# A change to a kernel

A Trainium2 kernel in raw Bass. Each change is traced through the code before it is run; then its result is given, and at the end why.

## The inputs

From the reference program:

~~~python
D_MODEL = 1024
BATCH = 1
SEQ = 256
DEPTH = 2
HEAD_DIM = 64
A_HEADS = 8
B_HEADS = 4
C_HEADS = 4
A_WIDTH = A_HEADS * HEAD_DIM
B_WIDTH = B_HEADS * HEAD_DIM
C_WIDTH = C_HEADS * HEAD_DIM
MIX_WIDTH = A_WIDTH + B_WIDTH + C_WIDTH
MOBA_BLOCK = 256
MOBA_TOPK = 3
MOBA_QCHUNK = 128
RET_CHUNK = 256
MLSTM_CHUNK = 128
PAD_MULT = 256
CONV_K = 4
RMS_EPS = 1e-6
HEAD_NORM_EPS = 1e-5
ROPE_BASE = 10000.0
SPLIT_SIZES = [A_WIDTH] * 4 + [B_WIDTH] * 4 + [C_WIDTH] * 5 + [C_HEADS, C_HEADS]
N_IN = sum(SPLIT_SIZES)
DEPTH_2 = 1
GRID_W = 64
D_MIX = D_MODEL
N_Q_HEADS = 8
N_KV_HEADS = 2
GQA_GROUP = N_Q_HEADS // N_KV_HEADS
ATTN_W = N_Q_HEADS * HEAD_DIM
KV_W = N_KV_HEADS * HEAD_DIM
LRU_W = D_MIX - ATTN_W
LRU_BLOCKS = 8
LRU_BW = LRU_W // LRU_BLOCKS
LRU_C = 8.0
CONV_W = 4
CONV_PAD_L = 2
ROPE_THETA = 10000.0
ROPE_HALF = HEAD_DIM // 2
Q_BLOCK = 128
N_EXPERTS = 32
TOP_K = 4
D_FF = D_MODEL
SWIGLU_ALPHA = 1.702
SWIGLU_LIMIT = 7.0
MOE_BLOCK = 256
NORM_EPS = 1e-5
def setup_inputs(seed=0):
    out = dict(first_inputs(seed))
    for name, value in second_inputs(seed + 1).items():
        if name != "x":
            out[name + "_2"] = value
    return out
def setup_inputs(seed=0):
    import zlib
    import numpy as np
    out = dict(_drawn_inputs(seed))
    spreads = {}
    factors = {'b_gate_2': 8.0, 'b_up_2': 24.172, 'b_down_2': 8.0}
    for name, (base, spread) in spreads.items():
        noise = np.random.default_rng([zlib.crc32(name.encode()), seed]).standard_normal(out[name].shape)
        drawn = base * np.exp(spread * noise) if base else spread * noise
        out[name] = __import__('jax').numpy.asarray(drawn.astype(out[name].dtype))
    for name, factor in factors.items():
        out[name] = (out[name] * factor).astype(out[name].dtype)
    return out
~~~

## The kernel

This version passes the check below. Parts that the changes do not touch are left out, as marked.

~~~python
from contextlib import ExitStack
import numpy as np
import concourse.bass as bass
from concourse import mybir
F32 = mybir.dt.float32
I32 = mybir.dt.int32
U32 = mybir.dt.uint32
ALU = mybir.AluOpType
ACT = mybir.ActivationFunctionType
AX = mybir.AxisListType.X
P = 128
D = 1024
S = 256
TC = S // P
KC = D // P
HD = 64
DEPTH = 2
A_HEADS, B_HEADS, C_HEADS = 8, 4, 4
LRU = 512
LC = LRU // P
Q_HEADS, KV_HEADS = 8, 2
E = 32
TOPK = 4
T = 32
Q = P // T
QD = D // Q
SLOTS = 6
SLOT = 4096
CAUSAL = 3 * P
LRU_C, SWIGLU_ALPHA, SWIGLU_LIMIT = 8.0, 1.702, 7.0
RMS_EPS, HEAD_EPS, NORM_EPS = 1e-6, 1e-5, 1e-5
SCALE = HD ** -0.5
IN_GROUPS = [(4096, 264), (3072, 512), (0, 512), (512, 512), (3584, 512),
             (1024, 512), (1536, 512), (2048, 512), (2560, 512)]
LAYER_TURNS = 12
IN2_GROUPS = [(768, 512), (512, 256), (0, 512), (1280, 512)]
BLOCK2_TURNS = 6
GATE_UP_LOADS = [(w, h) for h in range(2) for w in ("w_gate_2", "w_up_2")]
DOWN_LOADS = [("w_down_2", h) for h in range(2)]
EXPERT_TURNS = len(GATE_UP_LOADS) + len(DOWN_LOADS)
TR_L, PJ_L, SC_L = 16, 18, 27
ARG_L, RES_L, POW_L = 8, 11, 3
OUT_L = 4
PJ_0, OUT_0 = 5, 2
STEPS_L = 107
A_STEPS = 3
HIDDEN = 2 * (S // T) - 1
RING = 9
RING_EXPERTS = 3
MAX_BLOCKS = 64
TABLE = MAX_BLOCKS + S // T
# ... lines 52 to 56 left out
N_ROWS = DEPTH * N_ROWS1 + 68
N_ROW_LOADS, N_PARAM_LOADS = 3, 9 + 6
def shape_constants():
# ... lines 60 to 94 left out
    t["hid_at"] = np.tile(((np.arange(MAX_BLOCKS) + HIDDEN - 1) % HIDDEN * QD).astype(f), (P, 1))
    t["slot_iota"] = np.tile(np.arange(T, dtype=f), (P, Q))
    t["iota64"] = np.tile(np.arange(TABLE, dtype=f), (P, 1))
    t["filled"] = np.tile(np.concatenate([[-1.0], T * np.arange(1, S // T)]).astype(f), (P, 1))
# ... lines 99 to 104 left out
def build(nc, ins, out):
    consts_at = ins["consts_at"]
    ctx = ExitStack()
    with ctx:
        def sb(name, shape, dt=F32):
            return ctx.enter_context(nc.sbuf_tensor(name, shape, dt))
        def sem(name):
            return ctx.enter_context(nc.semaphore(name))
        ring = sb("ring", [P, SLOTS + 2, SLOT])
        def before(slot, at, shape):
            n = int(np.prod(shape))
            a = ring[:, SLOTS + slot, at:at + n]
            dims = "abc"[:len(shape)]
            return a.rearrange(f"p ({' '.join(dims)}) -> p {' '.join(dims)}", **dict(zip(dims, shape)))
        const = sb("const", [P, ins["consts"].shape[1]])
        def K(name):
            a, n = consts_at[name]
            return const[:, a:a + n]
        ident, ones = K("ident"), K("ones")
        x_mem = sb("x_mem", [P, TC * D + 6 * CAUSAL + 8 * S + C_HEADS * CAUSAL])
# ... lines 125 to 149 left out
        vgB = before(0, 2048, (TC, 512))
        agT = before(0, 0, (4, S))
        eg = before(0, 1024, (4, S))
        eB = before(0, 3072, (TC, 256))
        qkA = mem1[:, :].rearrange("p (c s) -> p c s", c=8)
        rawC = mem2[:, :].rearrange("p (c s) -> p c s", c=4)
        rawB = mem2[:, 0:4 * S].rearrange("p (c s) -> p c s", c=4)
        rotB = mem3[:, 0:4 * S].rearrange("p (c s) -> p c s", c=4)
        qkC = mem3[:, 4 * S:].rearrange("p (c s) -> p c s", c=4)
        wC = mem4[:, :].rearrange("p (h n) -> p h n", h=C_HEADS)
        sB = wC
        prob = mem5[:, 0:4 * CAUSAL].rearrange("p (h n) -> p h n", h=4)
        probT = mem5[:, 4 * CAUSAL:].rearrange("p (h n) -> p h n", h=2)
        rw = mem5[0:C_HEADS, :].rearrange("p (r n) -> p r n", r=9)
        xn_flat = xn[:, :, :].rearrange("p c d -> p (c d)")
        yBC = xn_flat[:, 0:512].rearrange("p (g d) -> p g d", d=HD)
        tmp = xn_flat[:, 512:1024].rearrange("p (g d) -> p g d", d=HD)
        eC = xn_flat[:, 1024:2048].rearrange("p (c n) -> p c n", c=TC)
        def four(a):
            return a.rearrange("p (c s) -> p c s", c=4)
        free_at = consts_at["swap"][0]
        lraw = mem2[:, :].rearrange("p (c s) -> p c s", c=4)
        xc, sq2 = four(mem3[:, 0:4 * S]), four(mem3[:, 4 * S:8 * S])
        flat2 = lambda a: a[:, :, :].rearrange("p c n -> p (c n)")
        gate = [[four(mem1[:, 0:4 * S]), four(mem1[:, 4 * S:8 * S])], [four(flat2(vA)), four(flat2(vgB))]]
        decay2 = [agT, eg]
        gel = four(xn_flat[:, 0:4 * S])
        lru_w = mem5[:, 0:2048].rearrange("p (u n) -> p u n", u=16)
        p2 = mem5[:, 0:2048].rearrange("p (h n) -> p h n", h=4)
        qk = mem4[:, 0:1280].rearrange("p (c h d) -> p c h d", c=TC, h=Q_HEADS + KV_HEADS)
        v2 = vC[:, :, :, :].rearrange("p c h d -> p (c h d)")[:, 0:2 * P].rearrange("p (c n) -> p c n", c=TC)
        rot1 = xn_flat[:, 1024:1664].rearrange("p (h d) -> p h d", d=HD)
        rot2 = mem2[:, 0:640].rearrange("p (h d) -> p h d", d=HD)
        qkT = const[:, free_at:free_at + 5 * S].rearrange("p (c s) -> p c s", c=5)
        pT2 = const[:, free_at + 5 * S:free_at + 9 * S].rearrange("p (j n) -> p j n", j=2)
        ao = four(xn_flat[:, 4 * S:8 * S])
        sqL, sqA = gate[1][1], sq2
        neg2, sum2, half_b = small[:, 80:88], small[:, 88:96], small[:, 192:208]
        def score_banks(pair):
            return PJ[0:2] if pair == 1 else SC
        def lam(i):
            return small[:, 136 + 8 * i:144 + 8 * i]
        top_at = sb("top_at", [P, TC, 8], U32)
        n_blocks, n_first = sb("n_blocks", [P, E], I32), sb("n_first", [P, E], I32)
# ... lines 194 to 196 left out
        def piece(*shape):
            n = int(np.prod(shape))
            a = mem2[:, at[0]:at[0] + n]
            at[0] += n
            return a if len(shape) == 1 else a.rearrange("p (c n) -> p c n", c=shape[0])
# ... lines 202 to 228 left out
        bank = [ctx.enter_context(nc.psum_tensor(f"bank{i}", [P, 512], F32)) for i in range(8)]
        PJ, TR, SC = bank[0:4], bank[4:6], bank[6:8]
        LB = [bank[6], bank[7], bank[4], bank[5]]
        OUT = [bank[2], bank[3], bank[6], bank[7]]
        GB, UB, YB, XGB = bank[0], bank[1], bank[4], bank[5]
        HTB, XTB = YB[:, 0:QD], YB[:, QD:2 * QD]
        x_in, consts_in = [sem(f"x_in{c}") for c in range(TC)], sem("consts_in")
        rows_in = sem("rows_in")
        ident_in = sem("ident_in")
        params_in, roww_in = sem("params_in"), sem("roww_in")
        w_in_slot = [sem(f"w_in_slot{i}") for i in range(SLOTS + 2)]
        expert_in = [sem(f"expert_in{i}") for i in range(RING)]
        half_used, down_used = sem("half_used"), sem("down_used")
        banks_clear = sem("banks_clear")
        load_begun = sem("load_begun")
        x_ready = sem("x_ready")
        xn_ready = sem("xn_ready")
        xw_ready = sem("xw_ready")
        tr_ready, tr_used = sem("tr_ready"), sem("tr_used")
        pj_ready, pj_used = sem("pj_ready"), sem("pj_used")
        sc_ready, sc_used = sem("sc_ready"), sem("sc_used")
        out_ready = sem("out_ready")
        act_arg, act_res = sem("act_arg"), sem("act_res")
        pow_arg, pow_res = sem("pow_arg"), sem("pow_res")
        probs_ready = sem("probs_ready")
        qkC_ready, rotB_ready = sem("qkC_ready"), sem("rotB_ready")
        yC_ready, yB_ready = sem("yC_ready"), sem("yB_ready")
        fills = sem("fills")
        dve_step = sem("dve_step")
        xc_ready, lru_w_in, lru_w_zero = sem("xc_ready"), sem("lru_w_in"), sem("lru_w_zero")
        qk_ready, lru_ready, y2_ready = sem("qk_ready"), sem("lru_ready"), sem("y2_ready")
        bias_in, bdown_in, wr_in = sem("bias_in"), sem("bdown_in"), sem("wr_in")
        mask_ready, gates_ready, count_ready = sem("mask_ready"), sem("gates_ready"), sem("count_ready")
        tables_ready, first_ready = sem("tables_ready"), sem("first_ready")
        out_done = sem("out_done")
        ex = {n: sem("ex_" + n) for n in
              ("sel", "xs", "xs_out", "xt", "xt_out", "g", "uc", "gc", "eg", "h", "ht", "ht_out", "hs", "y", "y_out", "sum", "added",
               "selg", "gt", "gt_out", "bsel", "out")}
        class Steps:
            def __init__(self, eng, s, base=0):
                self.eng, self.s, self.base, self.n = eng, s, base, 0
            def go(self, i):
                i.then_inc(self.s, 1)
                self.n += 1
            def wait(self):
                self.eng.wait_ge(self.s, self.base + self.n)
            def do(self, i):
                self.go(i)
                self.wait()
        param_loads = []
        def param(dst, src):
            param_loads.append((dst, src))
# ... lines 281 to 304 left out
            def load(slot, dst, src):
                sp.dma_start(dst, src).then_inc(w_in_slot[slot], 16)
            def load_cols(slot, w, c0, n):
                load(slot, ring[:, slot, 0:KC * n].rearrange("p (k n) -> p k n", n=n),
                     w[:, c0:c0 + n].rearrange("(k p) n -> p k n", p=P))
            def slot_free(turn, l):
                if turn >= SLOTS:
                    sp.wait_ge(pj_ready, l * PJ_L + (PJ_0 + 2 * (turn - SLOTS + 1)))
                elif turn in (3, 4):
                    sp.wait_ge(out_ready, l * OUT_L + (OUT_0 - 4 + turn))
                else:
                    sp.wait_ge(pj_ready, l * PJ_L + [1, 3, 5, 0, 0, 1][turn])
                sp.sem_inc(load_begun, 1)
# ... lines 318 to 338 left out
            def load_turn(e, at, n):
                name, h = (GATE_UP_LOADS + DOWN_LOADS)[at]
                src = ins[name][0, e, 512 * h:512 * (h + 1), :]
                sp.dma_start(weight_slot[n % RING], src.rearrange("a (p c) n -> p (a c n)", p=P)).then_inc(expert_in[n % RING], 16)
            def load_of(n):
                if n < 4:
                    return 0, n
                if n >= E * EXPERT_TURNS - 2:
                    return E - 1, n - E * EXPERT_TURNS + EXPERT_TURNS
                e, at = divmod(n - 4, EXPERT_TURNS)
                return (e + 1, at) if at < 4 else (e, at)
            def free_before_experts(n):
                if n < 4:
                    sp.wait_ge(pj_ready, PJ_0 + DEPTH * PJ_L + [2, 4, 6, 16][n])
                elif n < 6:
                    sp.wait_ge(out_ready, OUT_0 + OUT_L * DEPTH + n)
                elif n == 6:
                    sp.wait_ge(x_ready, 2 * DEPTH + 6)
                elif n == 7:
                    sp.wait_ge(out_ready, OUT_0 + OUT_L * DEPTH + 6)
                else:
                    sp.wait_ge(xn_ready, DEPTH + 2)
                    sp.wait_ge(out_ready, OUT_0 + OUT_L * DEPTH + 7)
# ... lines 362 to 396 left out
        def _(pool):
            def load(dst, src, s):
                pool.dma_start(dst, src).then_inc(s, 16)
            pool.memset(vC[:, :, :, HD:HD + 1], 1.0).then_inc(fills, 1)
            minus_half = small[:, 224:256]
            pool.memset(minus_half, -0.5).then_inc(fills, 1)
            load(wr[:, :, :], ins["w_router_2"][0].rearrange("(k p) n -> p k n", p=P), wr_in)
            load(roww[:, :], ins["final_norm_w"].partition_broadcast(P), roww_in)
            def power(n, count):
                pool.wait_ge(pow_arg, count)
                pool.tensor_tensor(small[:, 32:32 + n], small[:, 0:n], minus_half[:, 0:n], ALU.pow).then_inc(pow_res, 1)
            pool.wait_ge(fills, 2)
            with pool.Fori(0, DEPTH) as l:
                for i, n in enumerate((2, 8, 8)):
                    power(n, l * POW_L + (i + 1))
            base_pow = DEPTH * POW_L
            pow_count = [base_pow]
            def power2(n):
                pow_count[0] += 1
                power(n, pow_count[0])
            pool.wait_ge(sc_ready, DEPTH * SC_L)
            pool.memset(lru_w[:, :, :], 0.0).then_inc(lru_w_zero, 1)
            power2(4)
            pool.wait_ge(x_ready, 2 * DEPTH + 4)
            load(roww[:, :], ins["norm2_g_2"][0].partition_broadcast(P), roww_in)
            power2(20)
            power2(4)
            pool.wait_ge(x_ready, 2 * DEPTH + 6)
            load(bias[0:E, :], ins["b_gate_2"][0], bias_in)
            load(bias[E:2 * E, :], ins["b_up_2"][0], bias_in)
            load(bdown[:, :], ins["b_down_2"][0], bdown_in)
            power2(2)
            pool.wait_ge(xn_ready, DEPTH + 2)
            load(roww[:, :], ins["final_g_2"].partition_broadcast(P), roww_in)
            def next_hidden(j):
                at = pool.value_load(hid_at[0:1, bass.ds(j + 1, 1)], min_val=0, max_val=(HIDDEN - 1) * QD)
                pool.wait_ge(ex["ht_out"], j + 3)
                pool.wait_ge(ex["y"], j + 1)
                pool.tensor_copy(hT_sb, hT_all[:, bass.ds(at, QD)]).then_inc(ex["hs"], 1)
            pool.wait_ge(count_ready, 5)
            blocks = pool.value_load(n_total[0:1, 0:1], min_val=E, max_val=MAX_BLOCKS - 1)
            with pool.Fori(0, blocks) as j:
                next_hidden(j)
            power2(2)
        @block.scalar
        def _(act):
            A = nc.scalar.activation
            act.dma_start(x[:, 1, :], ins["x"][0, P:2 * P, :]).then_inc(x_in[1], 16)
            for dst, src in row_loads:
                act.dma_start(dst, src).then_inc(rows_in, 16)
            act.wait_ge(fills, 2)
            A(small[:, 255:256], small[:, 224:225], ACT.Square)
            def squares(s, ready, src, unread, at=64):
                for c in range(TC):
                    act.wait_ge(s, ready + (c + 1))
                    i = A(unread[:, c, :], src[:, c, :], ACT.Square, accum_out=small[:, at + c:at + 1 + c])
                i.then_inc(act_res, 1)
            with act.Fori(0, DEPTH) as l:
                def unit(u):
                    act.wait_ge(pj_ready, l * PJ_L + (PJ_0 + u + 1))
                    return PJ[u % 4]
                def used(i):
                    i.then_inc(pj_used, 1)
                def arg(n):
                    act.wait_ge(act_arg, l * ARG_L + n)
                def result(i):
                    i.then_inc(act_res, 1)
                def softmax_exp(pair):
                    arg(5 + pair)
                    for h in (2 * pair, 2 * pair + 1):
                        for j, (a, b) in enumerate(((0, P), (P, CAUSAL))):
                            n = 2 * (h % 4) + j
                            i = A(prob[:, h % 4, a:b], prob[:, h % 4, a:b], ACT.Exp, bias=small[:, 96 + n:97 + n],
                                  accum_out=small[:, 104 + n:105 + n])
                    result(i)
# ... lines 472 to 494 left out
                for pair in range(2):
                    act.wait_ge(sc_used, l * SC_L + (pair + 1))
                    w = wC[:, 2 * pair:2 * pair + 2, :]
                    result(A(w, w, ACT.Exp, scale=-1.0))
# ... lines 499 to 506 left out
                softmax_exp(1)
                act.wait_ge(qkC_ready, l + 1)
                for c in range(2):
                    b = unit(12 + c)[:, :].rearrange("p (c s) -> p c s", c=2)
# ... lines 511 to 521 left out
            n_arg = [DEPTH * ARG_L]
            def arg2():
                n_arg[0] += 1
                act.wait_ge(act_arg, n_arg[0])
            def unit2(u):
                act.wait_ge(pj_ready, DEPTH * PJ_L + PJ_0 + u + 1)
                return PJ[u % 4]
            def used2(i):
                i.then_inc(pj_used, 1)
            act.wait_ge(lru_w_zero, 1)
            for g, name in enumerate(("lru_wa_2", "lru_wi_2")):
                for d in range(2):
                    for j in range(2):
                        act.dma_start(lru_w[HD * j:HD * (j + 1), 8 * d + 4 * g:8 * d + 4 * g + 4, HD * j:HD * (j + 1)],
                                      ins[name][0, d].rearrange("(c j) i o -> j i c o", j=2)[j]).then_inc(lru_w_in, 16)
            squares(x_ready, 2 * DEPTH, x, mem3[:, :].rearrange("p (c d) -> p c d", c=TC))
            squares(xw_ready, 0, xn, mem1[:, :].rearrange("p (c d) -> p c d", c=TC), 66)
            arg2()
            A(lam(1), lam(0), ACT.Exp).then_inc(act_res, 1)
            arg2()
            A(lam(3), lam(2), ACT.Ln).then_inc(act_res, 1)
            for c in range(2):
# ... lines 544 to 546 left out
                b = unit2(2 + c)
                A(qk[:, c, 8:10, :], b[:, 0:P].rearrange("p (g d) -> p g d", d=HD), ACT.Copy)
                used2(A(v2[:, c, :], b[:, P:2 * P], ACT.Copy))
            for c in range(TC):
                b = unit2(4 + c)
                used2(A(qk[:, c, 0:8, :].rearrange("p (j g) d -> p g j d", g=2),
                        b[:, :].rearrange("p (g j d) -> p g j d", g=2, d=HD), ACT.Copy))
            for d in range(2):
                for g in range(2):
                    for h in range(2):
                        b = unit2(6 + 4 * d + 2 * g + h)
                        for j in range(2):
                            c = 2 * h + j
                            i = A(gate[d][g][:, c, :], b[:, S * j:S * (j + 1)], ACT.Tanh, scale=0.5,
                                  bias=half_b[:, 8 * g + 4 * d + c:8 * g + 4 * d + c + 1])
                        used2(i)
            for d in range(2):
                arg2()
                A(decay2[d][:, :, :], gate[d][0][:, :, :], ACT.Exp)
                A(gate[d][0][:, :, :], gate[d][0][:, :, :], ACT.Tanh).then_inc(act_res, 1)
            for pair in range(4):
                if pair == 2:
                    for d in range(2):
                        arg2()
                        A(gate[d][0][:, :, :], gate[d][0][:, :, :], ACT.Sqrt, scale=-1.0).then_inc(act_res, 1)
                    for c in range(2):
                        b = unit2(14 + c)
                        used2(A(gel[:, 2 * c:2 * c + 2, :], b[:, :].rearrange("p (c s) -> p c s", c=2),
                                ACT.Gelu_apprx_tanh))
                arg2()
                for j in range(2):
                    for c in range(TC):
                        n = 2 * j + c
                        i = A(p2[:, 2 * (pair % 2) + j, S * c:S * (c + 1)], score_banks(pair)[j][:, S * c:S * (c + 1)], ACT.Exp,
                              scale=SCALE, bias=neg2[:, 4 * (pair % 2) + n:4 * (pair % 2) + n + 1],
                              accum_out=sum2[:, 4 * (pair % 2) + n:4 * (pair % 2) + n + 1])
                i.then_inc(act_res, 1)
            for dst, src in ((sqL, gate[0][0]), (sqA, ao)):
                arg2()
                A(dst[:, :, :], src[:, :, :], ACT.Square).then_inc(act_res, 1)
            squares(x_ready, 2 * DEPTH + 4, x, xn)
            arg2()
            for c in range(TC):
                i = A(expL[:, c, :], logits[:, c, :], ACT.Exp, bias=negL[:, c:c + 1])
            i.then_inc(act_res, 1)
            act.wait_ge(ex["xs"], 1)
            by_chunk = lambda a: a.rearrange("q (p c) -> q c p", c=2)
            as_chunks = lambda a: a.rearrange("q (c p) -> q c p", c=2)
            A(as_chunks(xs_sb), by_chunk(GB[:, 0:QD]), ACT.Copy).then_inc(ex["xs_out"], 1)
            act.sem_inc(ex["ht_out"], 1)
            act.wait_ge(ex["xs"], 2)
            act.wait_ge(ex["xt"], 1)
            A(as_chunks(xs_sb), by_chunk(XGB[:, 0:QD]), ACT.Copy).then_inc(ex["xs_out"], 1)
            act.wait_ge(count_ready, 5)
            def turned_hidden(j):
                at = act.value_load(hid_at[0:1, bass.ds(j, 1)], min_val=0, max_val=(HIDDEN - 1) * QD)
                act.wait_ge(ex["ht"], j + 1)
                A(hT_all[:, bass.ds(at, QD)], HTB, ACT.Copy).then_inc(ex["ht_out"], 1)
            def gate_up(j):
                act.wait_ge(ex["g"], j + 1)
                A(u_sb, UB[2 * T:4 * T, :], ACT.Copy).then_inc(ex["uc"], 1)
                A(xT, XTB, ACT.Copy).then_inc(ex["xt_out"], 1)
                act.wait_ge(ex["gc"], j + 1)
                A(tanh_g, g_sb, ACT.Tanh, scale=SWIGLU_ALPHA / 2).then_inc(ex["eg"], 1)
                act.wait_ge(ex["xs"], j + 3)
                A(as_chunks(xs_sb), by_chunk(XGB[:, 0:QD]), ACT.Copy).then_inc(ex["xs_out"], 1)
            blocks = act.value_load(n_total[0:1, 0:1], min_val=E, max_val=MAX_BLOCKS - 1)
# ... lines 614 to 618 left out
            for c in range(TC):
                act.wait_ge(ex["out"], 1)
                for h in range(2):
                    n = 2 * c + h
# ... lines 623 to 625 left out
        def _(pe):
            mm = nc.tensor.matmul
            tp = nc.tensor.transpose
            def arrived(slot, n):
                pe.wait_ge(w_in_slot[slot], n * 16)
            def slot_cols(slot, n):
                return ring[:, slot, 0:KC * n].rearrange("p (k n) -> p k n", n=n)
            def project_T(b, w, c, n=2):
                for j in range(n):
                    for k in range(KC):
                        i = mm(b[:, S * j:S * j + S], w[:, k, P * (c + j):P * (c + j + 1)], hT[:, k, :],
                               start=(k == 0), stop=(k == KC - 1))
                return i
            def project(b, w, c, n):
                for k in range(KC):
                    i = mm(b[:, 0:n], hT[:, k, P * c:P * (c + 1)], w[:, k, 0:n], start=(k == 0), stop=(k == KC - 1))
                return i
            def causal_scores(b, stationary, moving, r):
                mm(b[:, 0:S], stationary[r:r + HD, 0:P], moving[r:r + HD, :], start=True, stop=True)
                return mm(b[:, S:CAUSAL], stationary[r:r + HD, P:S], moving[r:r + HD, P:S], start=True, stop=True,
                          skip_group_check=True)
# ... lines 647 to 652 left out
            with pe.Fori(0, DEPTH) as l:
                def pj(u):
                    if u >= 4:
                        pe.wait_ge(pj_used, l * PJ_L + (u - 3))
                    return PJ[u % 4]
                def tr(u):
                    pe.wait_ge(tr_used, l * TR_L + max(u, 1))
                    return TR[u % 2]
                def sc(u):
                    if u >= 2:
                        pe.wait_ge(sc_used, l * SC_L + (u - 1))
                    return SC[u % 2]
                def group(g, kind, parts=(0, 1)):
                    slot, n = g % SLOTS, IN_GROUPS[g][1]
                    arrived(slot, l * in_loads[slot] + (g // SLOTS + 1))
                    w = slot_cols(slot, n)
                    for j in parts:
                        b = pj(2 * g + j)
                        i = project_T(b, w, 2 * j) if kind == "T" else project(b, w, j, n)
                        i.then_inc(pj_ready, 1)
                def a_scores(pair):
                    u = [6, 10, 12, 15][pair]
                    banks = [sc(u), sc(u + 1)]
                    q, k = qkA[:, pair, :], qkA[:, 4 + pair, :]
                    for j in range(2):
                        for b, r in zip(banks, (0, HD)):
                            i = mm(b[:, P * j:CAUSAL if j else P], q[r:r + HD, P * j:P * (j + 1)],
                                   k[r:r + HD, 0:P * (j + 1)], start=True, stop=True, skip_group_check=True)
                            if j:
                                i.then_inc(sc_ready, 1)
                def a_turn(pair):
                    pe.wait_ge(probs_ready, l * 4 + (pair + 1))
                    for h in (2 * pair, 2 * pair + 1):
                        b = tr([6, 8, 10, 13][pair] + h % 2)
                        for j in range(3):
                            i = tp(b[:, P * j:P * (j + 1)], prob[:, h % 4, P * j:P * (j + 1)], ident)
                        i.then_inc(tr_ready, 1)
                def a_out(pair):
                    b = sc([14, 17, 24, 25][pair])
                    pe.wait_ge(tr_used, l * TR_L + [9, 11, 13, 16][pair])
                    for kc in range(2):
                        for j in range(2):
                            h = 2 * pair + j
                            src = probT[:, j, 0:S] if kc == 0 else probT[:, j, S:CAUSAL]
                            i = mm(b[HD * j:HD * (j + 1), P * kc:S], vA[:, kc, HD * h:HD * (h + 1)], src,
                                   start=(kc == 0), stop=(kc == 1), skip_group_check=True)
                    i.then_inc(sc_ready, 1)
# ... lines 700 to 774 left out
                def out_rows(k, lhs, first=False):
                    for c in range(TC):
                        for h in range(2):
                            mm(PJ[2 * c + h][:, :], lhs[:, P * c:P * (c + 1)], w_out[h][:, k, :], start=first, stop=False)
# ... lines 779 to 824 left out
            def tr2():
                pe.wait_ge(tr_used, tr_n[0] - 1)
                tr_n[0] += 1
                return TR[tr_n[0] % 2]
            def pj2(u):
                if u >= 4:
                    pe.wait_ge(pj_used, DEPTH * PJ_L + u - 3)
                return PJ[u % 4]
            def turn_tokens(s, ready, src):
                pe.wait_ge(s, ready)
                for u in range(4):
                    b = tr2()
                    for k in (2 * u, 2 * u + 1):
                        for c in range(TC):
                            o = S * (k - 2 * u) + P * c
                            i = tp(b[:, o:o + P], src[:, c, P * k:P * (k + 1)], ident)
                    i.then_inc(tr_ready, 1)
                pe.wait_ge(tr_used, tr_n[0])
            def group2(g, kind, u, parts=(0, 1)):
                slot, n = g, IN2_GROUPS[g][1]
                arrived(slot, DEPTH * in_loads[slot] + 1)
                w = slot_cols(slot, n)
                for j in parts:
                    b = pj2(u + j)
                    i = project_T(b, w, 2 * j) if kind == "T" else project(b, w, j, n)
                    i.then_inc(pj_ready, 1)
# ... lines 851 to 857 left out
            pe.wait_ge(lru_w_in, 16 * 8)
            pe.wait_ge(xc_ready, 1)
            for u in range(8):
                b = pj2(6 + u)
# ... lines 862 to 865 left out
            def scores2(pair):
                if pair == 1:
                    pe.wait_ge(pj_used, DEPTH * PJ_L + 14)
                elif pair > 1:
                    pe.wait_ge(act_res, DEPTH * RES_L + [7, 11][pair - 2])
                for c in range(TC):
                    for j in range(2):
                        r = HD * j
                        i = mm(score_banks(pair)[j][:, S * c:S * (c + 1)], qkT[r:r + HD, pair, P * c:P * (c + 1)],
                               qkT[r:r + HD, 4, :], start=True, stop=True, skip_group_check=True)
                        if c:
                            i.then_inc(sc_ready, 1)
# ... lines 878 to 889 left out
            def turn2(pair):
                pe.wait_ge(probs_ready, DEPTH * 4 + pair + 1)
                for j in range(2):
                    b = tr2()
                    for kc in range(2):
                        for c in range(TC):
                            i = tp(b[:, S * kc + P * c:S * kc + P * (c + 1)],
                                   p2[:, 2 * (pair % 2) + j, S * c + P * kc:S * c + P * (kc + 1)], ident)
                    i.then_inc(tr_ready, 1)
            def out2(pair):
                pe.wait_ge(tr_used, tr_n[0])
                b = tr2()
                r = HD * (pair % 2)
                for j in range(2):
                    for kc in range(2):
                        i = mm(b[r:r + HD, S * j:S * (j + 1)], v2[:, kc, HD * j:HD * (j + 1)],
                               pT2[:, j, S * kc:S * (kc + 1)], start=(kc == 0), stop=(kc == 1), skip_group_check=True)
                i.then_inc(tr_ready, 1)
            w = [slot_cols(4, 512), slot_cols(5, 512)]
            def attn_rows(ks, first):
                pe.wait_ge(y2_ready, 1 if first else 2)
                for n, k in enumerate(ks):
                    for c in range(TC):
                        for h in range(2):
                            i = mm(PJ[2 * c + h][:, :], yT[:, k, P * c:P * (c + 1)], w[h][:, k, :],
                                   start=(first and n == 0), stop=(not first and n == 1))
                return i
# ... lines 917 to 930 left out
            def lru_rows(n):
                c, h = n // 2, n % 2
                for k in range(4, 8):
                    i = mm(LB[n][:, :], yT[:, k, P * c:P * (c + 1)], w[h][:, k, :], start=(k == 4), stop=(k == 7))
                i.then_inc(out_ready, 1)
# ... lines 936 to 952 left out
            def contracted(a, q):
                return a.rearrange("k (h p b c) -> k h b p c", h=2, b=2, c=2)[:, q // 2, q % 2, :, :]
            def pairs_of(a):
                return a.rearrange("s (p c) -> s p c", c=2)
            def gather(dst):
                for c in range(TC):
                    for q in range(Q):
                        i = mm(pairs_of(dst[quarter[q], 0:QD]), sel[:, c, :], contracted(xn[:, c, :], q), start=(c == 0),
                               stop=(c == TC - 1), skip_group_check=True)
                return i
            def turn_tokens2(dst, src):
                for c in range(2):
                    i = tp(dst[:, P * c:P * (c + 1)], src[:, P * c:P * (c + 1)], ident)
                return i
            def gate_up_bank(q):
                return (GB if q < 2 else UB)[quarter[q], :]
            def gate_up_product(gate, up, h, chunks):
                w = [a.rearrange("p (c n) -> p c n", c=4) for a in (gate, up)]
                for c in chunks:
                    at = P * (c % 2) + T * (2 * h + c // 2)
                    for q in range(Q):
                        i = mm(gate_up_bank(q), xT[:, at:at + T], w[q // 2][:, c, 512 * (q % 2):512 * (q % 2 + 1)],
                               start=False, stop=(h == 1 and c == 3), skip_group_check=True)
                return i
            def down_product(slot, h):
                w = slot.rearrange("p (c n) -> p c n", c=4)
                for c in range(4):
                    at = 2 * T * c + T * h
                    for q in range(Q):
                        i = mm(YB[quarter[q], 0:QD], hT_sb[:, at:at + T], w[:, c, cols_of[q]], start=(h == 0 and c == 0),
                               stop=(h == 1 and c == 3), skip_group_check=True)
                return i
            def biases():
                for q in range(Q):
                    of = slice(E * (q // 2), E * (q // 2 + 1))
                    mm(gate_up_bank(q), bsel[of, :], bias[of, 512 * (q % 2):512 * (q % 2 + 1)], start=True, stop=False,
                       skip_group_check=True)
            def add_up(turn):
                for q in range(Q):
                    c = (q + turn) % 2
                    half = slice(QD * (q % 2), QD * (q % 2 + 1))
                    i = mm(OUT[2 * c + q // 2][:, half], gT[quarter[q], P * c:P * (c + 1)], y_sb[quarter[q], :],
                           start=False, stop=False, skip_group_check=True)
                return i
# ... lines 997 to 1063 left out
            def turn_hidden():
                for c in range(4):
                    i = tp(HTB[:, 2 * T * c:2 * T * (c + 1)], h_sb[:, P * c:P * (c + 1)], ident[0:2 * T, 0:2 * T])
                return i
# ... lines 1068 to 1100 left out
            def table(t, one, low, high):
                return pe.value_load(t[0:1, one], min_val=low, max_val=high)
            def arrived_load(n, rounds=0):
                pe.wait_ge(expert_in[n % RING], (rounds * (RING_EXPERTS * EXPERT_TURNS // RING) + (n // RING + 1)) * 16)
                return weight_slot[n % RING]
            def gate_up_then_down(e, one, at, rounds):
                before_e = table(n_first, one(e - 1), 0, MAX_BLOCKS - 2)
                downs = table(n_blocks, one(e - 1), 1, S // T)
                count = table(n_blocks, one(e), 1, S // T)
                weights = lambda t: arrived_load(4 + EXPERT_TURNS * at + t, rounds)
                first = before_e + downs
                with pe.Fori(0, count) as b:
                    gate_up(before_e, first + b, weights)
                with pe.Fori(0, downs) as b:
                    down(first + count, before_e + b, weights)
# ... lines 1116 to 1142 left out
        def _(v):
            tt, ts, stt = v.tensor_tensor, v.tensor_scalar, v.scalar_tensor_tensor
            def bc(a, n):
                return a.unsqueeze(2).to_broadcast([a.shape[0], a.shape[1], n])
            for c in range(TC):
# ... lines 1148 to 1152 left out
            with v.Fori(0, DEPTH) as l:
                st = Steps(v, dve_step, l * STEPS_L)
                def arg(i):
                    i.then_inc(act_arg, 1)
                def result(n):
                    v.wait_ge(act_res, l * RES_L + n)
                def tr(u):
                    v.wait_ge(tr_ready, l * TR_L + (u + 2))
                    return TR[u % 2]
                def tr_done(i):
                    i.then_inc(tr_used, 1)
                def sc(u):
                    v.wait_ge(sc_ready, l * SC_L + (u + 1))
                    return SC[u % 2]
                def sc_done(i):
                    i.then_inc(sc_used, 1)
                def gated(out, tanh, z):
                    return stt(out=out, in0=tanh, scalar=1.0, in1=z, op0=ALU.add, op1=ALU.mult)
                def head_norm(w, gate, nth, ready):
                    s = small[:, 128:136]
                    flat = yBC.rearrange("p (c h) d -> p c (h d)", c=TC)
# ... lines 1174 to 1238 left out
                result(4)
                gated(qkC[:, :, :], eg[:, :, :], qkC[:, :, :]).then_inc(qkC_ready, 1)
                acol, emcol = small[:, 80:88], small[:, 88:96]
                b = tr(5)
# ... lines 1243 to 1266 left out
                def a_softmax(pair):
                    neg = small[:, 96 + 4 * (pair % 2):100 + 4 * (pair % 2)]
                    for j in range(2):
                        h = 2 * pair + j
                        b = sc([6, 10, 12, 15][pair] + j)
                        sc_done(stt(out=prob[:, h % 4, :], in0=K("dist"), scalar=-(2.0 ** (-8.0 * (h + 1) / A_HEADS)),
                                    in1=b[:, 0:CAUSAL], op0=ALU.mult, op1=ALU.add))
                        v.wait_ge(sc_used, l * SC_L + ([6, 10, 12, 15][pair] + j + 1))
                        st.go(v.tensor_reduce(neg[:, 2 * j:2 * j + 1], prob[:, h % 4, 0:P], AX, ALU.max))
                        st.go(v.tensor_reduce(neg[:, 2 * j + 1:2 * j + 2], prob[:, h % 4, P:CAUSAL], AX, ALU.max))
                    st.wait()
                    arg(ts(neg, neg, -1.0, None, ALU.mult))
                def a_normalise(pair):
                    result(8 + pair)
                    s = small[:, 104 + 4 * (pair % 2):108 + 4 * (pair % 2)]
                    st.do(v.reciprocal(s, s))
                    for j in range(2):
                        h = (2 * pair + j) % 4
                        st.go(ts(prob[:, h, 0:P], prob[:, h, 0:P], s[:, 2 * j:2 * j + 1], None, ALU.mult))
                        i = ts(prob[:, h, P:CAUSAL], prob[:, h, P:CAUSAL], s[:, 2 * j + 1:2 * j + 2], None, ALU.mult)
                        if j:
                            i.then_inc(probs_ready, 1)
                        else:
                            st.go(i)
                def a_turned(pair):
                    for j in range(2):
                        b = tr([6, 8, 10, 13][pair] + j)
                        tr_done(v.tensor_copy(probT[:, j, :], b[:, 0:CAUSAL]))
                def a_gate(pair):
                    b = sc([14, 17, 24, 25][pair])
                    sc_done(stt(out=agT[:, pair, :], in0=b[:, 0:S], scalar=0.5, in1=agT[:, pair, :], op0=ALU.mult,
                                op1=ALU.mult))
# ... lines 1299 to 1373 left out
            n_pow, n_tr = [DEPTH * POW_L], [1 + DEPTH * TR_L]
            def arg2(i):
                i.then_inc(act_arg, 1)
            def result2():
                res.n += 1
                res.wait()
            def powered(i):
                i.then_inc(pow_arg, 1)
                n_pow[0] += 1
                v.wait_ge(pow_res, n_pow[0])
            def tr2():
                n_tr[0] += 1
                v.wait_ge(tr_ready, n_tr[0])
                return TR[n_tr[0] % 2]
            def tr2_done(i):
                i.then_inc(tr_used, 1)
            def rstd(eps):
                powered(ts(small[:, 0:2], small[:, 64:66], 1.0 / D, eps, ALU.mult, ALU.add))
            def turned_tokens(scale):
                for u in range(4):
                    b = tr2()
                    if scale is None:
                        tr2_done(v.tensor_copy(hT[:, 2 * u:2 * u + 2, :], b[:, :].rearrange("p (c s) -> p c s", c=2)))
                    else:
                        st.go(ts(hT[:, 2 * u, :], b[:, 0:S], scale(2 * u), None, ALU.mult))
                        tr2_done(ts(hT[:, 2 * u + 1, :], b[:, S:512], scale(2 * u + 1), None, ALU.mult))
# ... lines 1400 to 1443 left out
            for j in range(4):
                for c in range(LC):
                    if j == 0:
                        i = ts(xc[:, c, :], lraw[:, c, 0:S], col("conv_w", c), col("conv_b", c), ALU.mult, ALU.add)
                    else:
                        i = stt(out=xc[:, c, :], in0=lraw[:, c, j:j + S], scalar=col("conv_w", 4 * j + c), in1=xc[:, c, :],
                                op0=ALU.mult, op1=ALU.add)
                    i.then_inc(xc_ready, 1) if (j, c) == (3, 3) else st.go(i)
                if j < 3:
                    st.wait()
            v.wait_ge(xc_ready, 1)
            for c in range(TC):
                f = qk[:, c, :, :]
# ... lines 1457 to 1461 left out
                for a, n in ((0, Q_HEADS), (Q_HEADS, KV_HEADS)):
                    g = qk[:, c, a:a + n, :]
                    w = qkw[:, 1 if a else 0, :].unsqueeze(1).to_broadcast([P, n, HD])
                    st.go(tt(g, g, w, ALU.mult))
                st.wait()
                table = lambda name: K(name)[:, HD * c:HD * (c + 1)]
                st.go(tt(rot1, f, table("rope_cos").unsqueeze(1).to_broadcast([P, 10, HD]), ALU.mult))
                pairs = lambda a: a.rearrange("p h (a t i) -> p h a t i", a=2, t=2)
                sin = table("rope_sin").rearrange("p (a t i) -> p a t i", a=2, t=2)
                for t in range(2):
                    for a in range(2):
                        st.go(tt(pairs(rot2)[:, :, a, t, :], pairs(f)[:, :, a, 1 - t, :],
                                 sin[:, a, t, :].unsqueeze(1).to_broadcast([P, 10, 16]), ALU.mult))
                st.wait()
                st.do(tt(f, rot1, rot2, ALU.add))
            n_pow[0] += 1
            v.wait_ge(pow_res, n_pow[0])
            for c in range(TC):
                f = qk[:, c, :, :]
                i = tt(f, f, bc(small[:, 32 + 10 * c:42 + 10 * c], HD), ALU.mult)
                i.then_inc(qk_ready, 1) if c else st.go(i)
            for d in range(2):
                v.wait_ge(pj_used, DEPTH * PJ_L + 10 + 4 * d)
                c8 = lam(5)[:, 4 * d:4 * d + 4].unsqueeze(2).to_broadcast([P, LC, S])
                arg2(stt(out=gate[d][0][:, :, :], in0=gate[d][0][:, :, :], scalar=1.0, in1=c8, op0=ALU.add, op1=ALU.mult))
                st.go(stt(out=gate[d][1][:, :, :], in0=gate[d][1][:, :, :], scalar=1.0, in1=xc[:, :, :], op0=ALU.add,
                          op1=ALU.mult))
                if d == 0:
                    b = tr2()
                    tr2_done(v.tensor_copy(qkT[:, 4, :], b[:, 0:S]))
                    for n in range(2):
                        b = tr2()
                        tr2_done(v.tensor_copy(qkT[:, 2 * n:2 * n + 2, :], b[:, :].rearrange("p (c s) -> p c s", c=2)))
            def one_minus_a2(d):
                t = gate[d][0][:, :, :]
                st.do(tt(sq2[:, :, :], decay2[d][:, :, :], decay2[d][:, :, :], ALU.mult))
                arg2(stt(out=t, in0=sq2[:, :, :], scalar=1.0, in1=t, op0=ALU.add, op1=ALU.mult))
                v.wait_ge(act_arg, DEPTH * ARG_L + 7 + d)
            def recurrence(d):
                st.do(stt(out=gate[d][1][:, :, :], in0=gate[d][1][:, :, :], scalar=0.5, in1=gate[d][0][:, :, :],
                          op0=ALU.mult, op1=ALU.mult))
                way = (lambda a: a[:, ::-1]) if d else (lambda a: a)
                for c in range(LC):
                    st.go(v.tensor_tensor_scan(way(gate[d][0][:, c, :]), way(decay2[d][:, c, :]), way(gate[d][1][:, c, :]),
                                               0.0, ALU.mult, ALU.add))
            def weighted(src, key, chunks, first, ready):
                for n, c in enumerate(chunks):
                    i = ts(yT[:, first + c, :], src[:, c, :], col(key, c), None, ALU.mult)
                    i.then_inc(ready, 1) if n == len(chunks) - 1 else st.go(i)
            def maxima2(pair):
                neg = neg2[:, 4 * (pair % 2):4 * (pair % 2) + 4]
                v.wait_ge(sc_ready, DEPTH * SC_L + 2 * pair + 2)
                for j in range(2):
                    scores = score_banks(pair)[j][:, :].rearrange("p (c k) -> p c k", c=2)
                    st.go(v.tensor_reduce(neg[:, 2 * j:2 * j + 2], scores, AX, ALU.max))
                st.wait()
                arg2(ts(neg, neg, -SCALE, None, ALU.mult))
            def normalise2(pair):
                result2()
                s = sum2[:, 4 * (pair % 2):4 * (pair % 2) + 4]
                st.do(v.reciprocal(s, s))
                for j in range(2):
                    a = p2[:, 2 * (pair % 2) + j, :].rearrange("p (c k) -> p c k", c=2)
                    i = tt(a, a, bc(s[:, 2 * j:2 * j + 2], S), ALU.mult)
                    i.then_inc(probs_ready, 1) if j else st.go(i)
            def turned2(pair):
                for j in range(2):
                    b = tr2()
                    tr2_done(v.tensor_copy(pT2[:, j, :], b[:, :]))
            def out2(pair):
                b = tr2()
                r, c = HD * (pair % 2), pair // 2
                tr2_done(v.tensor_copy(ao[r:r + HD, c:c + 3:2, :], b[r:r + HD, :].rearrange("p (j s) -> p j s", j=2)))
            maxima2(0)
            maxima2(1)
            result2()
            result2()
            one_minus_a2(0)
            normalise2(0)
            one_minus_a2(1)
            turned2(0)
            normalise2(1)
            maxima2(2)
# ... lines 1545 to 1558 left out
            v.wait_ge(wr_in, 16)
            st.do(tt(wr[:, :, :], wr[:, :, :], bc(col("norm2", 0, KC), E), ALU.mult))
            lru = gate[0][0]
            st.wait()
            st.do(tt(lru[:, :, :], lru[:, :, :], gate[1][0][:, :, :], ALU.add))
            arg2(tt(lru[:, :, :], lru[:, :, :], gel[:, :, :], ALU.mult))
            out2(2)
            turned2(3)
# ... lines 1567 to 1569 left out
            r, c = HD * (3 % 2), 3 // 2
            arg2(v.tensor_copy(ao[r:r + HD, c:c + 3:2, :], b[r:r + HD, :].rearrange("p (j s) -> p j s", j=2)))
            v.wait_ge(act_arg, DEPTH * ARG_L + 12)
            v.sem_inc(tr_used, 1)
# ... lines 1574 to 1590 left out
            def select(at0, at1, ready):
                st2.go(ts(sel[:, 0, :], iota[:, 0:T], at0, None, ALU.is_equal))
                ts(sel[:, 1, :], iota[:, 0:T], at1, None, ALU.is_equal).then_inc(ready, 1)
# ... lines 1594 to 1629 left out
            st.do(v.reciprocal(rsum, rsum))
            tt(gates, gates, bc(rsum, E), ALU.mult).then_inc(gates_ready, 1)
            v.wait_ge(gates_ready, 1)
            st.go(ts(half_gates, gates, 0.5, None, ALU.mult))
# ... lines 1634 to 1655 left out
            st.do(ts(of_expert, blocks[0:2 * E, :], block_0, None, ALU.is_ge))
            stt(out=of_expert, in0=blocks[0:2 * E, :], scalar=block_1, in1=of_expert, op0=ALU.is_lt, op1=ALU.mult).then_inc(tables_ready, 1)
            b = tr2()
            tr2_done(ts(placeT, b[0:E, 0:S], slot_0[0:E, :], None, ALU.add))
# ... lines 1660 to 1693 left out
            def gate_up(j, step):
# ... lines 1695 to 1707 left out
                st2.do(stt(out=u_sb, in0=u_sb, scalar=1.0, in1=g_sb, op0=ALU.add, op1=ALU.mult))
                v.wait_ge(ex["eg"], j + 1)
                stt(out=chunked(h_sb), in0=natural(tanh_g), scalar=1.0, in1=natural(u_sb), op0=ALU.add,
                    op1=ALU.mult).then_inc(ex["h"], 1)
                assert st2.n == A_STEPS, f"A_STEPS = {st2.n}"
            def down(j):
                for c in range(TC):
                    i = ts(selg[:, c, :], iota, slot_at[:, c, bass.ds(j, 1)], slot_gate[:, c, bass.ds(j, 1)], ALU.is_equal,
                           ALU.mult)
                    i.then_inc(ex["selg"], 1)
                v.wait_ge(ex["gt"], j + 1)
                v.wait_ge(ex["added"], j + 1)
                v.tensor_copy(gT, XGB[:, 0:S]).then_inc(ex["gt_out"], 1)
                v.wait_ge(ex["y"], j + 2)
                v.tensor_copy(y_sb, YB[:, 0:QD]).then_inc(ex["y_out"], 1)
            def number(t, one, low, high):
                return v.value_load(t[0:1, one], min_val=low, max_val=high)
# ... lines 1725 to 1751 left out
_INS = ['x', 'norm_w', 'w_in', 'conv_w', 'conv_b', 'gate_bias', 'ret_norm_w', 'mlstm_norm_w', 'w_out', 'final_norm_w',
# ... lines 1753 to 1755 left out
def kernel(**inputs):
# ... lines 1757 to 1761 left out
    for name in _INS + ["consts"]:
        a = np.ascontiguousarray(tables if name == "consts" else inputs[name])
        arrays[f"in_{name}_dram"] = a
        args[name] = nc.dram_tensor(f"in_{name}_dram", a.shape, mybir.dt.from_np(a.dtype), kind="ExternalInput").ap()
    args["consts_at"] = where
    out = nc.dram_tensor("out_0_dram", (1, S, D), F32, kind="ExternalOutput").ap()
# ... lines 1768 to 1771 left out
~~~

## The check

Each version is built for the chip and then run in the instruction-level simulator with its race detector on. The run must end, and the outputs must be finite and agree with the reference within bounds. A version can fail by a data race, a semaphore race, a deadlock, NaN or inf, wrong values, a read of memory that it has not written, or a refusal by the build. The simulator fills memory that was never written with NaN and refuses most reads of bytes that still belong to an earlier tile.

## Change 1, to the kernel above

~~~diff
--- before.py
+++ after.py
@@ -172,7 +172,7 @@
         xc, sq2 = four(mem3[:, 0:4 * S]), four(mem3[:, 4 * S:8 * S])
         flat2 = lambda a: a[:, :, :].rearrange("p c n -> p (c n)")
         gate = [[four(mem1[:, 0:4 * S]), four(mem1[:, 4 * S:8 * S])], [four(flat2(vA)), four(flat2(vgB))]]
-        decay2 = [agT, eg]
+        decay2, decay_sq = [agT, eg], [sq2, xc]
         gel = four(xn_flat[:, 0:4 * S])
         lru_w = mem5[:, 0:2048].rearrange("p (u n) -> p u n", u=16)
         p2 = mem5[:, 0:2048].rearrange("p (h n) -> p h n", h=4)
@@ -250,7 +250,8 @@
         out_ready = sem("out_ready")
         act_arg, act_res = sem("act_arg"), sem("act_res")
         pow_arg, pow_res = sem("pow_arg"), sem("pow_res")
-        probs_ready = sem("probs_ready")
+        probs_ready, sums_inverse, squares_ready = sem("probs_ready"), sem("sums_inverse"), sem("squares_ready")
+        decay_ready = sem("decay_ready")
         qkC_ready, rotB_ready = sem("qkC_ready"), sem("rotB_ready")
         yC_ready, yB_ready = sem("yC_ready"), sem("yB_ready")
         fills = sem("fills")
@@ -420,6 +421,15 @@
             pool.wait_ge(x_ready, 2 * DEPTH + 4)
             load(roww[:, :], ins["norm2_g_2"][0].partition_broadcast(P), roww_in)
             power2(20)
+            def scaled(pair):
+                pool.wait_ge(sums_inverse, pair + 1)
+                for j in range(2):
+                    a = p2[:, 2 * (pair % 2) + j, :].rearrange("p (c k) -> p c k", c=2)
+                    s = sum2[:, 4 * (pair % 2) + 2 * j:4 * (pair % 2) + 2 * j + 2].unsqueeze(2).to_broadcast([P, 2, S])
+                    i = pool.tensor_tensor(a, a, s, ALU.mult)
+                i.then_inc(probs_ready, 1)
+            for pair in range(4):
+                scaled(pair)
             power2(4)
             pool.wait_ge(x_ready, 2 * DEPTH + 6)
             load(bias[0:E, :], ins["b_gate_2"][0], bias_in)
@@ -562,8 +572,11 @@
                         used2(i)
             for d in range(2):
                 arg2()
-                A(decay2[d][:, :, :], gate[d][0][:, :, :], ACT.Exp)
+                A(decay2[d][:, :, :], gate[d][0][:, :, :], ACT.Exp).then_inc(decay_ready, 1)
                 A(gate[d][0][:, :, :], gate[d][0][:, :, :], ACT.Tanh).then_inc(act_res, 1)
+                act.wait_ge(decay_ready, d + 1)
+                act.wait_ge(xc_ready, 2 + d)
+                A(decay_sq[d][:, :, :], decay2[d][:, :, :], ACT.Square).then_inc(squares_ready, 1)
             for pair in range(4):
                 if pair == 2:
                     for d in range(2):
@@ -1484,8 +1497,8 @@
                 v.wait_ge(pj_used, DEPTH * PJ_L + 10 + 4 * d)
                 c8 = lam(5)[:, 4 * d:4 * d + 4].unsqueeze(2).to_broadcast([P, LC, S])
                 arg2(stt(out=gate[d][0][:, :, :], in0=gate[d][0][:, :, :], scalar=1.0, in1=c8, op0=ALU.add, op1=ALU.mult))
-                st.go(stt(out=gate[d][1][:, :, :], in0=gate[d][1][:, :, :], scalar=1.0, in1=xc[:, :, :], op0=ALU.add,
-                          op1=ALU.mult))
+                stt(out=gate[d][1][:, :, :], in0=gate[d][1][:, :, :], scalar=1.0, in1=xc[:, :, :], op0=ALU.add,
+                    op1=ALU.mult).then_inc(xc_ready, 1)
                 if d == 0:
                     b = tr2()
                     tr2_done(v.tensor_copy(qkT[:, 4, :], b[:, 0:S]))
@@ -1494,10 +1507,11 @@
                         tr2_done(v.tensor_copy(qkT[:, 2 * n:2 * n + 2, :], b[:, :].rearrange("p (c s) -> p c s", c=2)))
             def one_minus_a2(d):
                 t = gate[d][0][:, :, :]
-                st.do(tt(sq2[:, :, :], decay2[d][:, :, :], decay2[d][:, :, :], ALU.mult))
-                arg2(stt(out=t, in0=sq2[:, :, :], scalar=1.0, in1=t, op0=ALU.add, op1=ALU.mult))
+                v.wait_ge(squares_ready, d + 1)
+                arg2(stt(out=t, in0=decay_sq[d][:, :, :], scalar=1.0, in1=t, op0=ALU.add, op1=ALU.mult))
                 v.wait_ge(act_arg, DEPTH * ARG_L + 7 + d)
             def recurrence(d):
+                v.wait_ge(xc_ready, 2 + d)
                 st.do(stt(out=gate[d][1][:, :, :], in0=gate[d][1][:, :, :], scalar=0.5, in1=gate[d][0][:, :, :],
                           op0=ALU.mult, op1=ALU.mult))
                 way = (lambda a: a[:, ::-1]) if d else (lambda a: a)
@@ -1519,11 +1533,7 @@
             def normalise2(pair):
                 result2()
                 s = sum2[:, 4 * (pair % 2):4 * (pair % 2) + 4]
-                st.do(v.reciprocal(s, s))
-                for j in range(2):
-                    a = p2[:, 2 * (pair % 2) + j, :].rearrange("p (c k) -> p c k", c=2)
-                    i = tt(a, a, bc(s[:, 2 * j:2 * j + 2], S), ALU.mult)
-                    i.then_inc(probs_ready, 1) if j else st.go(i)
+                v.reciprocal(s, s).then_inc(sums_inverse, 1)
             def turned2(pair):
                 for j in range(2):
                     b = tr2()
~~~

### Trace

1. Hunks in order.
   - `decay_sq = [sq2, xc]`: the two halves of mem3 become targets of squares.
   - New semaphores `sums_inverse`, `squares_ready`, `decay_ready`.
   - Pool: `scaled(pair)` four times between `power2(20)` and the next `power2(4)`. It multiplies p2 by sum2 in place and increments `probs_ready`.
   - Act: Exp increments `decay_ready`. After Tanh come waits on `decay_ready` and `xc_ready` 2+d, then Square into `decay_sq[d]` with `squares_ready`.
   - Vector: the gate[d][1] stt increments `xc_ready` instead of `dve_step`.
   - `one_minus_a2` loses its square and waits on `squares_ready`; `recurrence` waits on `xc_ready` 2+d.
   - `normalise2` keeps only the reciprocal, with `sums_inverse`.

2. Values of `xc_ready`. The last convolution instruction `(j, c) == (3, 3)` makes it 1, the d=0 stt 2, the d=1 stt 3. All three come from the Vector queue, which the Trainium skill gives as strict FIFO. PE and Vector wait for 1, and neither is misled by 2 or 3. Act waits for 2, then 3; `recurrence(0)` for 2 and `recurrence(1)` for 3. Each wait names exactly the increment it needs.

3. Can Act's Square d=0 land on live bytes in sq2 = mem3[4S:8S]? Act's own `squares(x_ready, 2 * DEPTH, x, mem3...)` wrote junk there. That write was reported through act_res, followed by Vector work and then xc_ready, so Act's wait for 2 places the Square after it. The old code's writer of sq2 was Vector's square, now removed. The next writer is `sqA` (Square of ao), behind an `arg2()` that Vector issues after `one_minus_a2(0)` has read sq2. Ordered on both sides.

4. Can Square d=1 overwrite xc too early? Its readers are the PE gate matmuls (units 6 to 13) and the two Vector stt. Act itself waited through `unit2(6 + 4 * d + 2 * g + h)` for all eight units before this loop, so PE has finished. The stt for d=0 and d=1 are covered by xc_ready 3. No printed line reads xc as convolution output afterwards.

5. Square reads decay2[d], which Exp on the same engine wrote. `act.wait_ge(decay_ready, d + 1)` sees 1 for d=0 and 2 for d=1, so the value has landed. Vector's scans read decay2[d] after the two initial `result2()` calls (Tanh follows Exp) and after `squares_ready`. Vector writes t = gate[d][0] in `one_minus_a2`; Tanh's output there is reported by act_res and again by the later Square. With a = decay, t becomes (a²+1)·tanh as before.

6. Could Act hang at `xc_ready` 2? Vector needs `pj_used` at DEPTH*PJ_L+10 for d=0 and +14 for d=1. Act has performed every `used2` for these units before entering the loop. Vector does `arg2(stt ...)`, then at once the xc_ready stt, so d=0 opens. For d=1 Vector first takes three tr2 banks from PE transposes of qk. Those depend on `qk_ready`, already signalled by Vector, and not on Act's Square. Act's d=1 `arg2()` already waited on that same Vector path. No cycle.

7. Self-ordering of gate[d][1] on Vector. The old `st.go` was covered by later `st.wait` calls. Now `recurrence(d)` waits for xc_ready 2+d before its stt reads and rewrites gate[d][1]. That covers the `stt`'s write of gate[d][1].

8. Other waits that went with removed lines. `st.do` in `one_minus_a2` also covered earlier `go`s, but `maxima2(0)` and `maxima2(1)` run first and each has `st.wait()`. The printed consumer of the scans has `st.do(tt(wr...))` and `st.wait()` before `tt(lru, lru, gate[1][0])`, so the scans are complete there. `recurrence(1)` touches gate[1], not the outputs of `recurrence(0)`. Lines 1545 to 1558 are left out and are not guessed at. The `st` count is tracked in Python, so 12 fewer steps move every later wait of that object; STEPS_L and A_STEPS concern other loops. The base of `st2` is left out.

9. Pool's multiply, pair 0. Act's Exp writes p2[0:2] and sum2[0:4] and increments act_res; Vector's `result2()` sees it; the reciprocal makes sums_inverse 1. Pool waits for 1, multiplies j=0 and then j=1, and increments probs_ready to DEPTH*4+1. PE's `turn2(0)` waits for that value. Does the increment on j=1 alone cover j=0? By the Trainium skill's GPSIMD page each Q7 core handles its own 16 partitions and moves to N+1 only after its share of N, and completion needs all eight cores with writes drained. So j=0 is complete on every core. Neither multiply reads the other's output, so that page's cross-core warning does not apply.

10. Middle trip, pair 2 reusing p2[0:2] and sum2[0:4]. Act's Exp for pair 2 waits for the arg2 of `maxima2(2)`, which follows `turned2(0)`. That waits for PE transposes of pair 0, which waited for Pool's probs_ready. Pool's reads of sum2 and writes of p2 therefore precede the Exp. Last trip, pair 3: its predecessor pair 1 follows the same chain provided `maxima2(3)` follows `turned2(1)`. That line is omitted, but PE's read of p2[2:4] already needed the same order.

11. `probs_ready` now has two incrementing engines: Vector in the layers, four per layer, and Pool afterwards. Pool's first increment follows sums_inverse, which Vector raises after all layer work, so the two sets cannot mix. PE's waits DEPTH*4+1 to +4 are met only by Pool's.

12. Pool queue order. `power2(20)` serves the qk norm, which Vector awaits through pow_res before `qk_ready` and before any maxima. The next `power2(4)` covers the sqL and sqA sums. sqA needs ao from `out2(3)`, hence probs of pair 3, hence `scaled(3)`. Putting the four `scaled` calls between them matches that order; Pool holds back no request that they need.

13. Legality. p2 and sum2 are SBUF, so Pool may touch them; the broadcast [P, 2, S] has the shape that `bc` gave. Square operands are float32 SBUF views of four by S on both sides. Three more semaphores leave the printed total under the 256 on the core, of which some are reserved.

14. Weighing. No fault was found in the printed lines. The riskiest new access is Act's Square d=1 over xc, closed by `act.wait_ge(xc_ready, 2 + d)` together with Act's earlier `unit2` waits. Next is Pool's in-place scaling, closed by `sums_inverse` and `probs_ready`. The remaining doubt is the omitted Vector stretch that might have leaned on `normalise2`'s waits. The forecast is a pass.

Verdict before the run: it passes the check (chance of passing: 86 in 100).

### Result

The version passed the check. It also gave the right result on a Trainium2 chip.

## Why change 1 passed

A near version failed with a data race:

~~~text
RaceCondition: Single-core race (core 0)
WRITE(x_mem) without proper synchronization with prior op READ(x_mem) which is DVE instruction #427, but this WRITE is only synchronized with DVE instructions through #426.
Prior Instruction I-3750 : DVE TensorScalarPtr out=[dt.float32@ring_set+26624:[[32768, 128], [1, 1024]]] in=[dt.float32@ring_set+26624:[[32768, 128], [1, 1024]], 1, dt.float32@x_mem_set+4352:[[7936, 128], [1, 1024]]] op0=AluOpType.add reverse0=False op1=AluOpType.mult reverse1=False apply_transpose=False is_tensor_scalar_addr=False is_scalar_tensor_tensor=True is_tensor_tensor_scan=False negate_second_output=False  update:S[dve_step]++1
[cut]
~~~

From that version to this one:

~~~diff
--- before.py
+++ after.py
@@ -576,4 +576,5 @@
                 A(gate[d][0][:, :, :], gate[d][0][:, :, :], ACT.Tanh).then_inc(act_res, 1)
                 act.wait_ge(decay_ready, d + 1)
+                act.wait_ge(xc_ready, 2 + d)
                 A(decay_sq[d][:, :, :], decay2[d][:, :, :], ACT.Square).then_inc(squares_ready, 1)
             for pair in range(4):
@@ -1497,6 +1498,6 @@
                 c8 = lam(5)[:, 4 * d:4 * d + 4].unsqueeze(2).to_broadcast([P, LC, S])
                 arg2(stt(out=gate[d][0][:, :, :], in0=gate[d][0][:, :, :], scalar=1.0, in1=c8, op0=ALU.add, op1=ALU.mult))
-                st.go(stt(out=gate[d][1][:, :, :], in0=gate[d][1][:, :, :], scalar=1.0, in1=xc[:, :, :], op0=ALU.add,
-                          op1=ALU.mult))
+                stt(out=gate[d][1][:, :, :], in0=gate[d][1][:, :, :], scalar=1.0, in1=xc[:, :, :], op0=ALU.add,
+                    op1=ALU.mult).then_inc(xc_ready, 1)
                 if d == 0:
                     b = tr2()
@@ -1511,4 +1512,5 @@
                 v.wait_ge(act_arg, DEPTH * ARG_L + 7 + d)
             def recurrence(d):
+                v.wait_ge(xc_ready, 2 + d)
                 st.do(stt(out=gate[d][1][:, :, :], in0=gate[d][1][:, :, :], scalar=0.5, in1=gate[d][0][:, :, :],
                           op0=ALU.mult, op1=ALU.mult))
~~~

The change makes the Scalar engine write `decay_sq[1] = xc`, which Vector also reads: the `stt` with `in1=xc[:, :, :]`. Vector issues `arg2(stt(... in0=gate[d][0] ...))` first, so `act_arg` covers Vector only through that instruction. The reader comes after it.

The near version had exactly this gap. Its message names Vector instruction #427 as a read of `x_mem` that increments `dve_step`, while the write is ordered only through #426. The output of #427 is at ring element 26624 = 6·4096 + 2048, which is `before(0, 2048, ...)`: `vgB`, hence `gate[1][1]` and d = 1. The message does not print the writer; likely it is the Square with `decay_sq[1]`.

In this version the reader carries `.then_inc(xc_ready, 1)`, and the Scalar engine executes `act.wait_ge(xc_ready, 2 + d)`. The convolution raises the semaphore to 1, then the two `stt` to 2 and 3, so the d = 1 Square waits for 3. That `stt` has left the `dve_step` count, and `v.wait_ge(xc_ready, 2 + d)` in `recurrence` covers its write of `gate[d][1]`.

The deciding rule comes from the message: a write on another engine must be synchronised with the prior reader or a later compute instruction of the reader's engine, and a semaphore raised by the instruction in front of the reader does not cover it.

The gate matmuls' reads of `xc` are covered by the `unit2` waits.

The trace in hindsight. The forecast was right. Step 4 decided it, with step 2's values 1, 2, 3: it names both `stt` as readers of `xc` and closes them with `xc_ready` 3, the gap that the near version shows. Step 7 checks the companion wait in `recurrence`. The recount of 12 removed steps holds: 2 gate `stt`, 2 squares and 8 from four `normalise2` calls.

Steps 8, 10 and 12 lean partly on left-out Vector lines. The pass settles for the simulator that no race, hang or wrong value follows from them; the separate chip run gave the right result.

To carry over. When an engine is given a buffer as new scratch space, find the last reader on every other engine and check that the semaphore waited on is raised by that reader, by a later compute instruction or drain of its engine, or by an engine that had first waited for one of these, not merely by the instruction just before the reader. When a reader's increment moves to another semaphore, check that its later same-engine consumers still have a wait that covers it.
